# A change to a kernel

A Trainium2 kernel in raw Bass. Each change is traced through the code before it is run; then its result is given, and at the end why.

## The inputs

From the reference program:

~~~python
D_MODEL = 1024
BATCH = 1
SEQ = 1024
DEPTH = 1
DEC_BATCH = 8
DEC_SEQ = 16
PAST_LEN = 512
CHUNK = 64
N_META = 16
CONV_WIDTH = 3
CONV_DIM = D_MODEL
SB_HEADS = 8
SB_HEAD_DIM = D_MODEL // SB_HEADS
SB_DIM = SB_HEADS * SB_HEAD_DIM
Q_BLOCK = 128
EPS = 1e-6
SPLITS = (CONV_DIM, CONV_DIM, CONV_DIM, CONV_DIM, SB_DIM, SB_DIM, SB_DIM, SB_DIM, D_MODEL, D_MODEL)
IN_DIM = sum(SPLITS)
SPLIT_OFFSETS = [int(o) for o in np.cumsum(SPLITS)[:-1]]
kernel_name = "gated_conv_stickbreak_hybrid_step"
_drawn_inputs = setup_inputs
def setup_inputs(seed: int = 0) -> dict:
    key = jax.random.key(seed)
    ks = jax.random.split(key, 16)
    nrm = jax.random.normal
    f32 = jnp.float32
    return {
        "x_prompt": nrm(ks[0], (BATCH, SEQ, D_MODEL), f32),
        "x_sample": nrm(ks[1], (DEC_BATCH, DEC_SEQ, D_MODEL), f32),
        "cache_k": nrm(ks[2], (DEPTH, DEC_BATCH, PAST_LEN, SB_HEADS, SB_HEAD_DIM), f32),
        "cache_v": nrm(ks[3], (DEPTH, DEC_BATCH, PAST_LEN, SB_HEADS, SB_HEAD_DIM), f32),
        "state_conv": nrm(ks[4], (DEPTH, DEC_BATCH, CONV_WIDTH - 1, CONV_DIM), f32),
        "meta_tokens": nrm(ks[5], (N_META, D_MODEL), f32),
        "norm_g": 1.0 + 0.01 * nrm(ks[6], (DEPTH, D_MODEL), f32),
        "w_in": nrm(ks[7], (DEPTH, D_MODEL, IN_DIM), f32) * D_MODEL ** -0.5,
        "b_in": 0.01 * nrm(ks[8], (DEPTH, IN_DIM), f32),
        "q_norm_g": 1.0 + 0.01 * nrm(ks[9], (DEPTH, SB_HEAD_DIM), f32),
        "k_norm_g": 1.0 + 0.01 * nrm(ks[10], (DEPTH, SB_HEAD_DIM), f32),
        "conv_w": nrm(ks[11], (DEPTH, CONV_WIDTH, CONV_DIM), f32) * CONV_WIDTH ** -0.5,
        "w_conv_o": nrm(ks[12], (DEPTH, CONV_DIM, D_MODEL), f32) * CONV_DIM ** -0.5,
        "w_sb_o": nrm(ks[13], (DEPTH, SB_DIM, D_MODEL), f32) * SB_DIM ** -0.5,
        "w_o": nrm(ks[14], (DEPTH, D_MODEL, D_MODEL), f32) * D_MODEL ** -0.5,
    }
def setup_inputs(seed=0):
    import zlib
    import numpy as np
    out = dict(_drawn_inputs(seed))
    spreads = {}
    factors = {'norm_g': 3.89,
     'b_in': 4.118,
     'q_norm_g': 64.0,
     'k_norm_g': 24.748,
     'cache_k': 8.0,
     'cache_v': 8.0,
     'state_conv': 3.353}
    for name, (base, spread) in spreads.items():
        noise = np.random.default_rng([zlib.crc32(name.encode()), seed]).standard_normal(out[name].shape)
        drawn = base * np.exp(spread * noise) if base else spread * noise
        out[name] = __import__('jax').numpy.asarray(drawn.astype(out[name].dtype))
    for name, factor in factors.items():
        out[name] = (out[name] * factor).astype(out[name].dtype)
    return out
~~~

## The kernel

This version passes the check below. Parts that the changes do not touch are left out, as marked.

~~~python
from collections import namedtuple
from contextlib import ExitStack
import concourse.bass as bass
from concourse import mybir
F32 = mybir.dt.float32
F32R = mybir.dt.float32r
BF16 = mybir.dt.bfloat16
ALU = mybir.AluOpType
ACT = mybir.ActivationFunctionType
P = 128
D = 1024
KC = D // P
META, SEQ, NB, DS, PAST = 16, 1024, 8, 16, 512
HEADS, HD = 8, 128
PT = SEQ // P
SAMPLE0 = META + SEQ
TOK = SAMPLE0 + NB * DS
LIVE = TOK - META
TILES = PT + 2
# ... lines 20 to 22 left out
HIDDEN = -1e30
OFF = {n: i * D for i, n in enumerate(["B", "C", "h", "z_c", "q", "k", "v", "z_s", "g_c", "g_s"])}
# ... lines 25 to 30 stand in the diff
    return META + t * P, META + (t + 1) * P
def row(t, i, a, b):
    return t[:, bass.ds(i, 1), a:b].rearrange("p o n -> p (o n)")
# ... lines 34 to 43 left out
class Core:
    def __init__(self, nc, ctx):
        self.nc, self.ctx = nc, ctx
    def sem(self, name):
        return self.ctx.enter_context(self.nc.semaphore(name))
    def sb(self, ctx, name, shape, dt=F32):
        return ctx.enter_context(self.nc.sbuf_tensor(name, shape, dt))
HELD = {}
def hold(eng, sem, value):
    eng.wait_ge(sem, value)
    eng.sem_inc(HELD["waits_held"], 1)
class WeightTiles:
    def __init__(self, c, ctx, name, slots, per_round, after=None, rounds=0):
# ... lines 57 to 73 left out
    def load(self, sp, i, j, src):
        s = j % self.slots
        sp.wait_ge(self.lo_ok, self.count(i, j) + 1)
        sp.dma_start(self.raw[:, s, :, :], src).then_inc(self.raw_in[s], 16)
    def split_hi(self, act, i, j):
        s = j % self.slots
        loads = i * (self.per_round // self.slots) + (self.base + j) // self.slots + 1
        act.wait_ge(self.raw_in[s], 16 * loads)
        act.activation(self.hi[:, s, :, :], self.raw[:, s, :, :], ACT.Copy).then_inc(self.hi_ok, 1)
    def split_lo(self, pool, i, j):
        s = j % self.slots
        pool.wait_ge(self.hi_ok, self.count(i, j) + 1)
        pool.tensor_tensor(self.lo[:, s, :, :], self.raw[:, s, :, :], self.hi[:, s, :, :].bitcast(F32),
                           ALU.subtract).then_inc(self.lo_ok, 1)
    def ready(self, pe, i, j):
        pe.wait_ge(self.lo_ok, self.count(i, j) + 1 + self.slots)
    def product(self, pe, j, out, right, ks=range(KC)):
        s = j % self.slots
        return split_product(pe, out, (lambda k: self.hi[:, s, k, :], lambda k: self.lo[:, s, k, :]), right, ks)
# ... lines 93 to 97 left out
def front(c, d):
    w_cols = d["w_in"][0].rearrange("(k p) (n e) -> p k n e", p=P, e=P)
    co_cols = d["w_conv_o"][0].rearrange("(k p) (n e) -> p k n e", p=P, e=P)
    names = ["C", "h", "B", "z_c"]
    with ExitStack() as ctx:
# ... lines 103 to 108 left out
        with ExitStack() as conv:
# ... lines 110 to 129 left out
            yh = c.sb(conv, "y_c_hi", [P, KC, LIVE], F32R)
            yl = c.sb(conv, "y_c_lo", [P, KC, LIVE], F32R)
        gate = c.sb(ctx, "gate_c", [P, LIVE])
        outs = c.sb(ctx, "gates_out", [P, 2, LIVE])
# ... lines 134 to 147 left out
    yh_ok = c.sem("yh_ok")
    yl_ok = c.sem("yl_ok")
# ... lines 150 to 152 left out
    g_full = c.sem("gate_bank_full")
    g_ok = c.sem("gate_c_ok")
# ... lines 155 to 160 stand in the diff
    g_banks = [c.bank_o, c.bank_s, c.bank_z[:, 0:512]]
    rows = [META if t == META_TILE else P for t in NORM_ORDER]
    def source(t):
        if t == META_TILE:
            return d["meta_tokens"]
        if t == SAMPLE_TILE:
            return d["x_sample"].rearrange("b s d -> (b s) d")
# ... lines 168 to 173 stand in the diff
            return co_cols[:, :, bass.ds(b, 1), :]
        return w_cols[:, :, bass.ds(b + OFF["g_s" if j % 3 else "g_c"] // P, 1), :]
    def sync(sp, load_qkv, first_loads):
        def load_conv(i, j):
            w.load(sp, i, j, w_cols[:, :, bass.ds(i + OFF[names[j]] // P, 1), :])
# ... lines 179 to 202 left out
        def two_blocks(i, more):
            for b in range(2):
                if b == 0 or more:
                    load_gate(i, 3 * b + 3)
                    load_gate(i, 3 * b + 4)
                n = 2 * i + b
                if b and not more:
                    sp.wait_ge(yl_ok, 3 * KC)
                    load_qkv(sp, 0)
                sp.wait_ge(m_ok, 3 * n + 3)
                sp.dma_start(d["m1"][bass.ds(n, 1)].rearrange("o p n -> (o p) n"), outs[:, 0, :]).then_inc(m_stored, 16)
                if b == 0 or more:
                    load_gate(i, 3 * b + 5)
                else:
                    first_loads(sp)
                sp.wait_ge(s_ok, 3 * n + 3 + 3)
                sp.dma_start(d["sgate"][bass.ds(n, 1)].rearrange("o p n -> (o p) n"), outs[:, 1, :]).then_inc(s_stored, 16)
        for j in range(3):
            load_gate(0, j)
# ... lines 222 to 230 stand in the diff
    def gpsimd(pool):
        w.start_pool(pool)
# ... lines 233 to 238 left out
        for p, n in enumerate(rows):
            pool.wait_ge(squared, p + 1)
            pool.tensor_scalar(ms[0:n, p:p + 1], ss[0:n, p:p + 1], 1.0 / D, EPS,
                               ALU.mult, ALU.add).then_inc(mean_ok, 1)
# ... lines 243 to 270 left out
    def tensor(pe):
# ... lines 272 to 318 left out
        for j in range(1, 4):
            w.ready(pe, 0, j)
            for n in range(3):
                conv_chunk(0, j, n)
        with pe.Fori(1, KC) as i:
            for j in range(4):
                w.ready(pe, i, j)
                for n in range(3):
                    conv_chunk(i, j, n)
        pe.wait_ge(last_ok, 2 * KC)
# ... lines 329 to 345 stand in the diff
                        pe.wait_ge(m_ok, 3 * b + n + 1)
# ... lines 347 to 355 stand in the diff
            act.wait_ge(x_in[p % 4], 16 * (p // 4 + 1))
# ... lines 357 to 360 left out
        def hi(p):
            n, (c0, c1) = rows[p], tile_cols(NORM_ORDER[p])
            for j in range(2):
                act.wait_ge(turned, 2 * p + j + 1)
                act.activation(c.xh[:, 4 * j:4 * j + 4, c0:c1],
# ... lines 366 to 378 left out
        def one_conv(i, more):
            def rest_of_y(n):
                c0, c1 = CHL[n]
                hold(act, y_ok, 3 * i + n + 1)
                act.activation(row(yh, i, c0 - META, c1 - META),
                               yt[:, c0 - META:c1 - META], ACT.Copy).then_inc(yh_ok, 1)
# ... lines 385 to 391 left out
            for n, (c0, c1) in enumerate(CHL):
# ... lines 393 to 396 left out
                if n == 0:
                    if more:
                        w.split_hi(act, i + 1, 0)
                    else:
                        wg.split_hi(act, 0, 0)
                if n:
                    rest_of_y(n - 1)
            if more:
                w.split_hi(act, i + 1, 1)
            else:
                wg.split_hi(act, 0, 1)
            rest_of_y(2)
        act.wait_ge(small_out, 3)
# ... lines 410 to 441 stand in the diff
            dve.wait_ge(rstd_ok, p + 1)
            if p >= 3:
                dve.wait_ge(turned, 2 * (p - 2))
            dve.scalar_tensor_tensor(out=xn[0:n, p % 3, :], in0=xr[0:n, p % 4, :],
                                     scalar=rs[0:n, p:p + 1], in1=c.bank_z[0:n, 0:D],
                                     op0=ALU.mult, op1=ALU.mult).then_inc(normed, 1)
        def lo(p):
            n, (c0, c1) = rows[p], tile_cols(NORM_ORDER[p])
            for j in range(2):
                dve.wait_ge(hi_ok, 2 * p + j + 1)
                dve.tensor_tensor(c.xl[:, 4 * j:4 * j + 4, c0:c1],
                                  x_banks[p % 2][j][:, :].rearrange("p (k n) -> p k n", k=4)[:, :, 0:n],
                                  c.xh[:, 4 * j:4 * j + 4, c0:c1].bitcast(F32), ALU.subtract).then_inc(lo_ok, 1)
# ... lines 455 to 470 left out
        with dve.Fori(0, KC) as i:
# ... lines 472 to 483 left out
            dve.scalar_tensor_tensor(out=us[:, :, 2:DS + 2],
# ... lines 485 to 487 left out
                                     op0=ALU.add, op1=ALU.mult).then_inc(d_out, 1)
            dve.wait_ge(u_ok, 2 * i + 2)
            dve.wait_ge(d_out, 9 * i + 3 + 2)
            for r in range(3):
# ... lines 492 to 496 left out
                for dst, src in pairs:
                    if r == 0:
                        dve.tensor_scalar(dst, src, wr, None, ALU.mult).then_inc(tap_ok, 1)
                    else:
                        dve.scalar_tensor_tensor(out=dst, in0=src, scalar=wr, in1=dst,
                                                 op0=ALU.mult, op1=ALU.add).then_inc(tap_ok, 1)
# ... lines 503 to 507 left out
            for n, (c0, c1) in enumerate(CHL):
# ... lines 509 to 511 left out
                dve.scalar_tensor_tensor(out=t, in0=banks[q % 2][:, 0:c1 - c0], scalar=bias("B", i), in1=t,
                                         op0=ALU.add, op1=ALU.mult).then_inc(d_out, 1)
            for n, (c0, c1) in enumerate(CHL):
# ... lines 515 to 517 left out
                dve.scalar_tensor_tensor(out=sg[:, a:b], in0=banks[q % 2][:, 0:c1 - c0], scalar=bias("z_c", i),
                                         in1=sg[:, a:b], op0=ALU.add, op1=ALU.mult).then_inc(d_out, 1)
                dve.wait_ge(d_out, 9 * i + 7 + n + 2)
                dve.tensor_tensor(yt[:, a:b], sg[:, a:b], tap[:, a:b], ALU.mult).then_inc(y_ok, 1)
                dve.wait_ge(yh_ok, 3 * i + n + 1)
                dve.tensor_tensor(row(yl, i, a, b), yt[:, a:b],
                                  row(yh, i, a, b).bitcast(F32), ALU.subtract).then_inc(yl_ok, 1)
# ... lines 525 to 539 stand in the diff
        eng.wait_ge(s_ok, 3 * KC + 3)
    def all_stored(eng):
        eng.wait_ge(stored, 32)
        eng.wait_ge(m_stored, 16 * (KC + 1))
        eng.wait_ge(s_stored, 16 * (KC + 1))
# ... lines 545 to 548 left out
ORDER = [7, 6, 5, 4, "samples", 3, 2, 1, 0]
UNITS = len(ORDER)
SAMPLE_UNIT = ORDER.index("samples")
PROMPT_UNITS = UNITS - 1
FIRST_P, NPROJ = TILES + 1, TILES + 3
FIRST_T, NT, NGROUPS = TILES, 38, 14
QUADS, KEYS = 4, PAST // P
# ... lines 556 to 570 left out
def slot_steps(slot, nxt):
    before, after = [], []
# ... lines 573 to 578 left out
    if slot < UNITS + 1:
# ... lines 580 to 583 left out
        if slot == UNITS:
            after += [("o", 0), ("o", 1)]
        if slot >= 2 and nxt:
            after.append(("x", slot - 2))
# ... lines 588 to 594 stand in the diff
    order = [step for slot in range(UNITS + 1) for part in slot_steps(slot, nxt) for step in part]
    assert not nxt or len(order) == NT
    return {key: n for n, key in enumerate(order)}
def attention(c, d, buf, front_stored, following):
# ... lines 599 to 603 left out
    wz, w3, w3h, w3l, bias3, gain, qk, v = buf.wz, buf.w3, buf.w3h, buf.w3l, buf.bias3, buf.gain, buf.qk, buf.v
    qkn, junk, ss, ms, rs, half = buf.qkn, buf.junk, buf.ss, buf.ms, buf.rs, buf.half
# ... lines 606 to 612 stand in the diff
    proj_ok, proj_out = c.sem("proj_bank_full"), c.sem("proj_bank_out")
    t_full, t_out = c.sem("turn_bank_full"), c.sem("turn_bank_out")
# ... lines 615 to 626 left out
    zsig_ok = c.sem("z_sig_ok")
    y_ok, y_stored = c.sem("y_s_ok"), c.sem("y_s_stored")
# ... lines 629 to 634 stand in the diff
        n = plan[key]
        return FIRST_T + NT * h + n, c.bank_t[n % 2]
    def proj_bank(h, par, n):
        return FIRST_P + NPROJ * h + n, c.bank_p[(FIRST_P + par + n) % 2]
    def z_bank(h, par, n):
# ... lines 640 to 645 stand in the diff
        for h in range(HEADS):
            head(h, h % 2, h // 2, h + 1 < HEADS, h + 2 < HEADS)
    def load_qkv(sp, h, js=range(3)):
        for j in js:
            sp.dma_start(w3[:, :, j * P:(j + 1) * P], w_cols[:, :, head_block("qkv"[j], h), :]).then_inc(w3_in, 16)
# ... lines 651 to 655 left out
    def load_z(sp, h):
        sp.dma_start(wz.raw[:, 0, :, :], w_cols[:, :, head_block("z_s", h), :]).then_inc(wz.raw_in[0], 16)
# ... lines 658 to 662 left out
    def split_qkv_hi(act, h):
        act.wait_ge(w3_in, 48 * (h + 1))
        for j in range(4):
            k = slice(2 * j, 2 * j + 2)
            act.activation(w3h[:, k, :], w3[:, k, :], ACT.Copy).then_inc(w3_hi, 1)
    def first_splits(act):
        split_qkv_hi(act, 0)
    def sync(sp):
# ... lines 671 to 674 left out
        def load_v(h, j):
            src = cache_v[j // KEYS, j % KEYS]
            sp.dma_start(vc[j % KEYS // 2][:, j % 2, :, :], src[:, :, bass.ds(h, 1), :].rearrange("p c o d -> p c (o d)")
                         ).then_inc(v_in[j % KEYS], 16)
        def store(h, q, t):
# ... lines 680 to 685 left out
                dk, dv = (d[x][0, 0, c0:c1] for x in ("k_prompt", "v_prompt"))
            sp.dma_start(dk[:, bass.ds(h, 1), :].rearrange("t o d -> t (o d)"),
# ... lines 688 to 693 stand in the diff
                if j + 2 < NB or nxt:
                    hold(sp, t_full, turn_bank(h, plan, ("k", j))[0] + 1)
                    load_k(h if j + 2 < NB else h + 1, (j + 2) % NB)
            def next_values(j):
                if j < KEYS or nxt:
                    hold(sp, cache_values_ok, NB * h + j + 1)
# ... lines 700 to 706 stand in the diff
                if slot == 0 and nxt2:
                    sp.wait_ge(w3_lo, 4 * h + 8)
                    load_qkv(sp, h + 2)
                if slot == 1 and nxt2:
                    sp.wait_ge(wz.lo_ok, h + 2 + 1)
# ... lines 712 to 724 stand in the diff
                        next_values(KEYS * VALUE_SLOTS.index(slot) + n)
                if slot and nxt:
                    store(h + 1, 1 - par, slot - 1)
            if nxt:
                store(h + 1, 1 - par, TILES - 2)
                sp.wait_ge(y_ok, h + 1)
                sp.dma_start(d["ys"][bass.ds(h, 1)].rearrange("o p n -> (o p) n"), ot[:, :]).then_inc(y_stored, 16)
# ... lines 732 to 740 left out
        sp.wait_ge(w3_lo, 4)
        for t in range(TILES):
            store(0, 0, t)
            if t < 3:
                load_qkv(sp, 1, [t])
            if t == FIRST_Z_AFTER + 2:
# ... lines 747 to 752 stand in the diff
    def gpsimd(pool):
        def rstd(h, t):
            n, s = rows_of(t), t % 2
            a = 1 if t == META_TILE else 0
            hold(pool, sq_ok, TILES * h + t + 1)
            pool.tensor_scalar(ms[0:n, s, a:2], ss[0:n, s, a:2], 1.0 / HD, EPS, ALU.mult, ALU.add).then_inc(mean_ok, 1)
            pool.wait_ge(mean_ok, TILES * h + t + 1)
            pool.tensor_tensor(rs[0:n, s, a:2], ms[0:n, s, a:2], half[0:n, a:2], ALU.pow).then_inc(rstd_ok, 1)
        def split_qkv_lo(h):
            for j in range(4):
                k = slice(2 * j, 2 * j + 2)
                pool.wait_ge(w3_hi, 4 * h + j + 1)
                pool.tensor_tensor(w3l[:, k, :], w3[:, k, :], w3h[:, k, :].bitcast(F32),
                                   ALU.subtract).then_inc(w3_lo, 1)
        def head(h, par, pairs, nxt, nxt2):
            pool.wait_ge(t_out, FIRST_T + NT * h + 1)
            hold(pool, kq_ok, NB * h + 2)
# ... lines 770 to 772 left out
            if nxt:
                split_qkv_lo(h + 1)
                rstd(h + 1, 0)
                wz.split_lo(pool, h + 1, 0)
                for t in range(1, TILES):
# ... lines 778 to 790 stand in the diff
        pool.memset(qbd[:, :, :, :], 0.0).then_inc(half_ok, 1)
        pool.memset(at_meta[:, :, :], 0.0).then_inc(half_ok, 1)
# ... lines 793 to 795 left out
        for t in range(TILES):
            rstd(0, t)
            if t == FIRST_Z_AFTER:
                wz.split_lo(pool, 0, 0)
        all_heads(pool, head)
    def tensor(pe):
        def project(h, t, number, between=None):
            n, (c0, c1) = rows_of(t), tile_cols(t)
            a = P if t == META_TILE else 0
            num, bank = number
            pe.wait_ge(proj_out, num + 1)
            for j in range(4):
                if j == 2 and between:
                    between()
                if t == 0:
                    pe.wait_ge(w3_lo, 4 * h + j + 1)
                mm = split_product(pe, bank[0:n, a:3 * P], (lambda k: c.xh[:, k, c0:c1], lambda k: c.xl[:, k, c0:c1]),
                                   (lambda k: w3h[:, k, a:3 * P], lambda k: w3l[:, k, a:3 * P]), (2 * j, 2 * j + 1))
            mm.then_inc(proj_ok, 1)
        def turn_rows(h, t, number):
            n = rows_of(t)
            num, bank = number
# ... lines 818 to 820 left out
            else:
                pe.wait_ge(t_out, num + 1)
                pe.transpose(bank[:, 0:P], qkn[0:n, t % 2, 0:P], c.ident[0:n, 0:n])
            pe.transpose(bank[:, P:P + n], qkn[0:n, t % 2, P:2 * P], c.ident[0:n, 0:n]).then_inc(t_full, 1)
        def silu_gate(h, n, number, between=None):
            c0, c1 = CHL[n]
            num, bank = number
            if n == 0:
                wz.ready(pe, h, 0)
            pe.wait_ge(proj_out, num + 1)
            wz.product(pe, 0, bank[:, 0:c1 - c0], x_moving(c, c0, c1), range(KC - 2))
# ... lines 832 to 837 stand in the diff
                pe.matmul(c.bank_z[:, 0:P], qk[:, par, 0, SAMPLE0:TOK], qk[:, par, 1, SAMPLE0:TOK],
# ... lines 839 to 851 left out
            num, bank = turn_bank(h, plan, ("m", u))
            pe.wait_ge(t_out, num + 1)
            pe.matmul(bank[:, 0:META], q, qk[:, par, 1, 0:META], start=True, stop=True).then_inc(t_full, 1)
        def turn_cache(h, plan, j):
            num, bank = turn_bank(h, plan, ("k", j))
            pe.wait_ge(k_in[j % 2], 16 * (NB // 2 * h + j // 2 + 1))
            pe.wait_ge(t_out, num + 1)
# ... lines 859 to 870 left out
        def turn_a(h, par, plan, u, g):
            slot = (par + u) % 2
            num, bank = turn_bank(h, plan, ("a", u, g))
            if g == 0:
                pe.wait_ge(a_ok, UNITS * h + u + 1)
            pe.wait_ge(t_out, num + 1)
# ... lines 877 to 897 left out
        def cache_values(h, par, plan, j):
# ... lines 899 to 901 left out
            outs = [c.bank_s[32 * q:32 * (q + 1), s * P:(s + 1) * P] for q in range(QUADS)]
# ... lines 903 to 911 left out
        def turn_values(h, plan, s):
            num, bank = turn_bank(h, plan, ("o", s))
            pe.wait_ge(cache_values_out, h + 1)
            pe.wait_ge(t_out, num + 1)
            pe.transpose(bank[:, 0:P], os[:, s, :], c.ident[:, :]).then_inc(t_full, 1)
        def head(h, par, pairs, nxt, nxt2):
# ... lines 918 to 920 left out
            silu_gate(h, 1, z_bank(h, par, 1))
            pe.wait_ge(t_out, FIRST_T + NT * h + 2)
# ... lines 923 to 930 stand in the diff
                    scores(h, par, slot, plan)
                groups = len(value_groups(u))
                for g in range(min(groups, 2)):
# ... lines 934 to 941 stand in the diff
                        break
                    if step[0] == "k":
                        turn_cache(h, plan, step[1])
                    elif step[0] == "a":
                        turn_a(h, par, plan, u, step[2])
                    elif step[0] == "o":
# ... lines 948 to 978 left out
    def scalar(act):
# ... lines 980 to 986 left out
        def copy_rows(q, t, number):
            n, (c0, c1) = rows_of(t), tile_cols(t)
            num, bank = number
            act.wait_ge(t_full, num + 1)
            if t == META_TILE:
                act.activation(qk[:, q, 1, c0:c1], bank[:, P:P + n], ACT.Copy).then_inc(t_out, 1)
# ... lines 993 to 995 left out
        def sigmoids(slot, parts, first, second):
            for m, (dst, scale, sem) in enumerate([(keep, -SCALE, first), (beta, SCALE, second)]):
# ... lines 998 to 1001 left out
        def betas(h, par, u, plan):
            slot, w = (par + u) % 2, width(u)
            act.wait_ge(score_ok, UNITS * h + u + 1)
# ... lines 1005 to 1011 left out
            num, bank = turn_bank(h, plan, ("m", u))
            act.wait_ge(t_full, num + 1)
            sigmoids(slot, [(0, META, bank[:, 0:META])], None, t_out)
            sigmoids(slot, [(META, w, c.bank_z[:, 0:w - META])], keep_ok, beta_ok)
        def copy_cache_k(h, plan, b):
            num, bank = turn_bank(h, plan, ("k", b))
            act.wait_ge(t_full, num + 1)
            act.wait_ge(kq_ok, NB * h + b + 1)
            act.activation(kt[:, b % 2, :], bank[:, :], ACT.Copy).then_inc(t_out, 1)
        def copy_a(h, plan, u, g):
            items, gg = value_groups(u)[g], groups_before(u) + g
            num, bank = turn_bank(h, plan, ("a", u, g))
            act.wait_ge(t_full, num + 1)
            if u == SAMPLE_UNIT:
                a, n = (PAST, P) if items == ["new"] else (0, PAST)
                act.activation(ats[:, a:a + n], bank[:, 0:n], ACT.Copy).then_inc(t_out, 1)
# ... lines 1028 to 1033 left out
            act.activation(at[:, gg % 2, a:len(items) * P], bank[:, a:len(items) * P], ACT.Copy).then_inc(t_out, 1)
# ... lines 1035 to 1038 left out
        def copy_o(h, plan, s):
            num, bank = turn_bank(h, plan, ("o", s))
            act.wait_ge(t_full, num + 1)
# ... lines 1042 to 1044 left out
        def z_sigmoid(h, n, number):
            c0, c1 = CHL[n]
            num, bank = number
            hold(act, proj_ok, num + 1)
            act.activation(zs[:, c0 - META:c1 - META], bank[:, 0:c1 - c0], ACT.Sigmoid,
                           bias=c.bias[:, head_block("z_s", h)]).then_inc(zsig_ok, 1)
        def split_y_hi(k, src):
            act.activation(c.xh[:, k, 0:LIVE], src, ACT.Copy).then_inc(yh_ok, 1)
        def head(h, par, pairs, nxt, nxt2):
            plan = plans[nxt]
            def turned(step):
                if step[0] == "k":
                    copy_cache_k(h, plan, step[1])
                elif step[0] == "a":
                    copy_a(h, plan, step[1], step[2])
                elif step[0] == "o":
                    copy_o(h, plan, step[1])
                elif step[0] == "x":
                    copy_rows(1 - par, step[1], turn_bank(h, plan, step))
            turned(("k", 0))
            turned(("k", 1))
            if nxt:
# ... lines 1067 to 1083 stand in the diff
                for step in after:
                    if slot < UNITS or step[1] < TILES - 2:
# ... lines 1086 to 1088 left out
                if slot == 1 and nxt:
                    wz.split_hi(act, h + 1, 0)
# ... lines 1091 to 1096 stand in the diff
                turned(("x", TILES - 1))
                act.wait_ge(y_ok, h + 1)
                z_sigmoid(h + 1, 0, proj_bank(h, par, 2 + TILES))
            else:
                for n, (a, e) in enumerate(LIVE_CHUNKS):
                    act.wait_ge(y_ok, HEADS + n)
                    act.activation(c.xh[:, HEADS - 1, a:e], ot[:, a:e], ACT.Copy).then_inc(yh_ok, 1)
# ... lines 1104 to 1115 left out
    def vector(dve):
        def rows(h, q, pairs, t, number):
            n, s = rows_of(t), t % 2
            a = P if t == META_TILE else 0
            num, bank = number
            dve.wait_ge(proj_ok, num + 1)
# ... lines 1122 to 1127 left out
            dve.tensor_tensor(v[0:n, q, t, :], bank[0:n, 2 * P:3 * P], bias3[0:n, 2 * P:3 * P],
                              ALU.add).then_inc(proj_out, 1)
# ... lines 1130 to 1137 left out
        def sticks(h, par, u):
# ... lines 1139 to 1141 left out
            dve.tensor_tensor_scan(young_first, young_first, young_first, 1.0,
                                   ALU.mult, ALU.bypass).then_inc(scan_ok, 1)
            dve.wait_ge(scan_ok, n + 1)
            dve.wait_ge(beta_ok, n + 1 + 1)
            dve.tensor_tensor(beta[:, slot, 0:w - 1], beta[:, slot, 0:w - 1], keep[:, slot, 1:w],
                              ALU.mult).then_inc(a_ok, 1)
# ... lines 1148 to 1155 left out
        def z_silu(h, n, number):
            c0, c1 = CHL[n]
            z = zs[:, c0 - META:c1 - META]
            dve.wait_ge(zsig_ok, 3 * h + n + 1)
# ... lines 1160 to 1176 stand in the diff
                if nxt:
                    normalise(h + 1, slot - 1)
            dve.wait_ge(o_out, PROMPT_UNITS * h + PROMPT_UNITS + 1)
            dve.wait_ge(t_out, turn_bank(h, plan, ("o", 1))[0] + 1 + 2)
            for a, e in [(0, LIVE)] if nxt else LIVE_CHUNKS:
                dve.tensor_tensor(ot[:, a:e], zs[:, a:e], ot[:, a:e], ALU.mult).then_inc(y_ok, 1)
            if nxt:
                rows(h + 1, 1 - par, pairs + par, TILES - 1, proj_bank(h, par, 2 + TILES - 1))
                normalise(h + 1, TILES - 1)
                z_silu(h + 1, 0, proj_bank(h, par, 2 + TILES))
            else:
                for n, (a, e) in enumerate(LIVE_CHUNKS):
                    dve.wait_ge(yh_ok, HEADS + n)
                    dve.tensor_tensor(c.xl[:, HEADS - 1, a:e], ot[:, a:e], c.xh[:, HEADS - 1, a:e].bitcast(F32),
                                      ALU.subtract).then_inc(y_last_ok, 1)
        dve.sem_inc(proj_out, 2)
# ... lines 1193 to 1201 left out
    def y_split(eng):
        eng.wait_ge(yl_ok, HEADS - 1)
# ... lines 1204 to 1207 left out
def merge_and_output(c, d, e):
# ... lines 1209 to 1213 left out
    w, mh, ml, sg, m1, xt, yo = e.w, e.mh, e.ml, e.sg, e.m1, e.xt, e.yo
# ... lines 1215 to 1217 left out
    gated, summed = c.sem("so_gated"), c.sem("m_summed")
# ... lines 1219 to 1245 left out
    def sync(sp, parts_free):
        def load_parts(i, s):
            n = bass.ds(2 * i + s, 1)
            sp.dma_start(sg[:, s, :], d["sgate"][n].rearrange("o p n -> (o p) n")).then_inc(g_in[s], 16)
            sp.dma_start(m1[:, s, :], d["m1"][n].rearrange("o p n -> (o p) n")).then_inc(m_in[s], 16)
# ... lines 1251 to 1335 left out
    def tensor(pe, y_split, last_y_split):
        def merge_pair(i, first):
            for s in range(2):
                w.ready(pe, i, s)
                for n, (a, b) in enumerate(chunks):
                    out, y = so_banks[3 * s + n][:, 0:b - a], x_moving(c, a, b)
                    pe.wait_ge(gated, 6 * i + 3 * s + n + 1)
# ... lines 1343 to 1354 left out
        def product(n, kt):
            t, half = outputs[n]
            hi, lo = wo_parts(half * KC + kt)
            mm = split_product(pe, o_banks[n % PT][:, :],
                               (lambda k: mh[:, k, t * P:(t + 1) * P], lambda k: ml[:, k, t * P:(t + 1) * P]),
                               (lambda k: hi, lambda k: lo), [kt])
            if kt == KC - 1:
                mm.then_inc(full, 1)
        for half in range(2):
            for kt in range(KC):
# ... lines 1365 to 1367 left out
                for t in range(PT):
                    if kt == 0:
                        if half:
                            pe.wait_ge(added, t + 1)
                        elif t >= 2:
                            pe.wait_ge(gated, 6 * (ROUNDS - 1) + t - 2 + 1 + 6)
# ... lines 1374 to 1378 left out
    first = Group()
    first.weights, first.first_loads, first.first_splits, first.credits = w, first_loads, first_splits, credits
    return Programs(sync, gpsimd, tensor, scalar, vector), first
def late_buffers(c):
# ... lines 1383 to 1389 left out
    with ExitStack() as ctx:
# ... lines 1391 to 1399 left out
        b.w3 = c.sb(ctx, "wqkv_raw", [P, KC, 3 * P])
# ... lines 1401 to 1420 left out
        e.ml = c.sb(ctx, "m_lo", [P, KC, LIVE], F32R)
# ... lines 1422 to 1424 left out
    return b, e
# ... lines 1426 to 1431 stand in the diff
        HELD["waits_held"] = c.sem("waits_held")
        c.bank_z = ctx.enter_context(nc.psum_tensor("bank_z", [P, 2 * 512], F32))
        c.bank_s = ctx.enter_context(nc.psum_tensor("bank_s", [P, 512], F32))
# ... lines 1435 to 1440 left out
        c.xh = c.sb(ctx, "x_hi", [P, KC, TOK], F32R)
        c.xl = c.sb(ctx, "x_lo", [P, KC, TOK], F32R)
        first, front_done = front(c, d)
# ... lines 1444 to 1493 left out
~~~

## The check

Each version is built for the chip and then run in the instruction-level simulator with its race detector on. The run must end, and the outputs must be finite and agree with the reference within bounds. A version can fail by a data race, a semaphore race, a deadlock, NaN or inf, wrong values, a read of memory that it has not written, or a refusal by the build. The simulator fills memory that was never written with NaN and refuses most reads of bytes that still belong to an earlier tile.

## Change 1, to the kernel above

~~~diff
--- before.py
+++ after.py
@@ -25,6 +25,9 @@
 CH = [(0, META + 384), (META + 384, META + 768), (META + 768, TOK)]
 CHL = [(META, META + 384), (META + 384, META + 768), (META + 768, TOK)]
 LIVE_CHUNKS = [(a - META, e - META) for a, e in CHL]
+LATE = 384
+LATE_BLOCKS = 6
+LATE_PAIRS = LATE_BLOCKS // 2
 def tile_cols(t):
     if t == META_TILE:
         return 0, META
@@ -155,6 +158,7 @@
     m_ok = c.sem("m1_ok")
     s_ok = c.sem("gate_s_ok")
     m_stored, s_stored = c.sem("m1_stored"), c.sem("gate_s_stored")
+    yc_stored = c.sem("y_c_part_stored")
     x_banks = [c.bank_t, (c.bank_s, c.bank_o)]
     small_bank = c.bank_p[1]
     banks = [c.bank_p[0], c.bank_p[1]]
@@ -168,6 +172,10 @@
         return d["x_prompt"][0, t * P:(t + 1) * P, :]
     def bias(name, i):
         return c.bias[:, bass.ds(i + OFF[name] // P, 1)]
+    def gates_before(i, b, late):
+        if late:
+            return i * 16 + 8 * b
+        return 8 * LATE_BLOCKS + 9 * (2 * i + b - LATE_BLOCKS)
     def gate_tile(j, i):
         b = i + j // 3
         if j % 3 == 1:
@@ -222,9 +230,13 @@
         sp.wait_ge(last_out, 2)
         sp.dma_start(d["conv_prompt"][0, 0], last_rows[0:2, :]).then_inc(stored, 16)
         sp.dma_start(d["conv_sample"][0].rearrange("b j c -> (b j) c"), last_rows[2:18, :]).then_inc(stored, 16)
+        sp.wait_ge(yl_ok, 3 * KC)
+        sp.dma_start(d["yc"][0], yh[:, :, 0:LATE].bitcast(F32)).then_inc(yc_stored, 16)
+        sp.dma_start(d["yc"][1], yl[:, :, 0:LATE].bitcast(F32)).then_inc(yc_stored, 16)
         with sp.Fori(0, KC // 2 - 1) as i:
             two_blocks(i, True)
         two_blocks(KC // 2 - 1, False)
+        sp.wait_ge(yc_stored, 32)
         sp.wait_ge(stored, 32)
         sp.wait_ge(m_stored, 16 * (KC + 1))
         sp.wait_ge(s_stored, 16 * (KC + 1))
@@ -329,17 +341,19 @@
         for k in range(KC):
             mm = pe.transpose(c.bank_z[0:18, k * P:(k + 1) * P], last[:, k, :], c.ident[:, :])
         mm.then_inc(last_turned, 1)
-        def two_blocks(i, first):
+        def two_blocks(i, first, late):
             for j in range(6):
                 b = 2 * i + j // 3
                 wg.ready(pe, i, j)
                 for n, (c0, c1) in enumerate(CHL):
+                    if late and j % 3 == 1 and n == 0:
+                        continue
                     if j % 3 == 0:
                         if first and j == 0 and n == 2:
                             pe.wait_ge(last_out, 1)
                         pe.wait_ge(s_ok, 3 * b + n + 1)
                     elif j % 3 == 1:
-                        if first and j == 1 and n == 0:
+                        if first and j == 1 and n == 1:
                             pe.wait_ge(yl_ok, 3 * KC)
                         pe.wait_ge(g_ok, 3 * b + n + 1)
                     else:
@@ -347,9 +361,11 @@
                     right = x_moving(c, c0, c1) if j % 3 != 1 else (
                         lambda k: yh[:, k, c0 - META:c1 - META], lambda k: yl[:, k, c0 - META:c1 - META])
                     wg.product(pe, j, g_banks[n][:, 0:c1 - c0], right).then_inc(g_full, 1)
-        two_blocks(0, True)
-        with pe.Fori(1, KC // 2) as i:
-            two_blocks(i, False)
+        two_blocks(0, True, True)
+        with pe.Fori(1, LATE_PAIRS) as i:
+            two_blocks(i, False, True)
+        for i in range(LATE_PAIRS, KC // 2):
+            two_blocks(i, False, False)
     def scalar(act, first_splits):
         def square(p):
             n = rows[p]
@@ -410,32 +426,35 @@
         with act.Fori(0, KC - 1) as i:
             one_conv(i, True)
         one_conv(KC - 1, False)
-        def two_blocks(i, more):
+        def two_blocks(i, more, late):
             for b in range(2):
                 m = 2 * i + b
+                g0, n_co = gates_before(i, b, late), 2 if late else 3
                 def split(j):
                     if b == 0 or more or j < 3:
                         jj = 3 * b + j
                         wg.split_hi(act, *((i, jj) if jj < 6 else (i + 1, jj - 6)))
                 for n, (c0, c1) in enumerate(CHL):
-                    hold(act, g_full, 9 * m + n + 1)
+                    hold(act, g_full, g0 + n + 1)
                     act.activation(gate[:, c0 - META:c1 - META], g_banks[n][:, 0:c1 - c0], ACT.Sigmoid,
                                    bias=bias("g_c", m)).then_inc(g_ok, 1)
                 split(2)
-                act.wait_ge(g_full, 9 * m + 6)
+                act.wait_ge(g_full, g0 + 3 + n_co)
                 split(3)
                 if b and not more:
+                    act.wait_ge(yc_stored, 32)
                     first_splits(act)
                 act.wait_ge(s_stored, 16 * m + 16)
                 for n, (c0, c1) in enumerate(CHL):
-                    hold(act, g_full, 9 * m + 6 + n + 1)
+                    hold(act, g_full, g0 + 3 + n_co + n + 1)
                     act.activation(outs[:, 1, c0 - META:c1 - META], g_banks[n][:, 0:c1 - c0], ACT.Sigmoid,
                                    bias=bias("g_s", m)).then_inc(s_ok, 1)
                 split(4)
         act.wait_ge(yl_ok, 3 * KC)
-        with act.Fori(0, KC // 2 - 1) as i:
-            two_blocks(i, True)
-        two_blocks(KC // 2 - 1, False)
+        with act.Fori(0, LATE_PAIRS) as i:
+            two_blocks(i, True, True)
+        for i in range(LATE_PAIRS, KC // 2):
+            two_blocks(i, i + 1 < KC // 2, False)
     def vector(dve):
         def normalise(p):
             n = rows[p]
@@ -525,15 +544,24 @@
         dve.wait_ge(last_turned, 1)
         dve.tensor_copy(last_rows[:, 0:512], c.bank_z[0:18, 0:512]).then_inc(last_out, 1)
         dve.tensor_copy(last_rows[:, 512:1024], c.bank_z[0:18, 512:1024]).then_inc(last_out, 1)
-        with dve.Fori(0, KC) as i:
+        def gated(i, late):
+            g0 = 8 * i if late else 8 * LATE_BLOCKS + 9 * (i - LATE_BLOCKS)
             dve.wait_ge(m_stored, 16 * i + 16)
             for n, (c0, c1) in enumerate(CHL):
-                dve.wait_ge(g_full, 9 * i + 3 + n + 1)
                 dve.wait_ge(g_ok, 3 * i + n + 1)
+                if late and n == 0:
+                    dve.tensor_copy(outs[:, 0, 0:LATE], gate[:, 0:LATE]).then_inc(m_ok, 1)
+                    continue
+                dve.wait_ge(g_full, g0 + (2 if late else 3) + n + 1)
                 dve.tensor_tensor(outs[:, 0, c0 - META:c1 - META], g_banks[n][:, 0:c1 - c0],
                                   gate[:, c0 - META:c1 - META], ALU.mult).then_inc(m_ok, 1)
+        with dve.Fori(0, LATE_BLOCKS) as i:
+            gated(i, True)
+        for i in range(LATE_BLOCKS, KC):
+            gated(i, False)
     def y_c_used(eng):
-        eng.wait_ge(g_full, 9 * (KC - 1) + 6)
+        eng.wait_ge(g_full, gates_before(KC // 2 - 1, 1, False) + 6)
+        eng.wait_ge(yc_stored, 32)
     def conv_banks_read(eng):
         eng.wait_ge(d_out, 9 * KC + 2)
     def gate_banks_read(eng):
@@ -588,7 +616,6 @@
         if slot == UNITS and nxt:
             after += [("x", TILES - 2), ("x", TILES - 1)]
     return before, after
-LATE_Z = 3
 FIRST_Z_AFTER = 3
 Y_AGAIN = {3: [0], 4: [1, 2], 5: [3], 6: [4], 7: [5, 6]}
 def turn_plan(nxt):
@@ -606,7 +633,10 @@
     beta, keep, at, ats, kc, vc, kt = buf.beta, buf.keep, buf.at, buf.ats, buf.kc, buf.vc, buf.kt
     at_meta = buf.at_meta
     qbd, ot, zs, os = buf.qbd, buf.ot, buf.zs, buf.os
-    y_again = w3[:, :, :].rearrange("p k e -> p (k e)")
+    w3_flat = w3[:, :, :].rearrange("p k e -> p (k e)")
+    y_again = w3_flat[:, 0:2 * LIVE]
+    co_gate = [w3_flat[:, 2 * LIVE + s * LATE:2 * LIVE + (s + 1) * LATE] for s in range(2)]
+    co_cols = d["w_conv_o"][0].rearrange("(k p) (n e) -> p k n e", p=P, e=P)
     gain_in, half_ok = c.sem("gain_in"), c.sem("half_ok")
     w3_in, w3_hi, w3_lo = c.sem("wqkv_in"), c.sem("wqkv_hi_ok"), c.sem("wqkv_lo_ok")
     b3_in = c.sem("bias_qkv_in")
@@ -629,6 +659,9 @@
     y_in = [c.sem(f"y_s_in{s}") for s in range(2)]
     yh_ok, yl_ok = c.sem("y_s_hi_ok"), c.sem("y_s_lo_ok")
     y_last_ok = c.sem("last_y_s_lo_ok")
+    yc_in = c.sem("y_c_part_in")
+    co_gate_in = [c.sem(f"co_gate_in{s}") for s in range(2)]
+    co_stored = [c.sem(f"co_stored{s}") for s in range(2)]
     def rows_of(t):
         return META if t == META_TILE else P
     def turn_bank(h, plan, key):
@@ -640,6 +673,8 @@
         if n:
             return proj_bank(h, par, n - 1)
         return FIRST_P + NPROJ * h - 1, c.bank_p[(FIRST_P + par - 1) % 2]
+    def co_bank(b):
+        return proj_bank(HEADS - 1, (HEADS - 1) % 2, 2 + b)
     def head_block(name, h):
         return bass.ds(h + OFF[name] // P, 1)
     def all_heads(eng, head):
@@ -688,6 +723,14 @@
                          qkn[0:n, t % 2, P:2 * P]).then_inc(k_stored[t % 2], 16)
             sp.dma_start(dv[:, bass.ds(h, 1), :].rearrange("t o d -> t (o d)"),
                          v[0:n, q, t, :]).then_inc(v_stored[q], 16)
+        def load_co(b):
+            wz.load(sp, HEADS + b, 0, co_cols[:, :, bass.ds(b, 1), :])
+            if b >= 2:
+                sp.wait_ge(co_stored[b % 2], 16 * (b // 2))
+            sp.dma_start(co_gate[b % 2], d["m1"][b][:, 0:LATE]).then_inc(co_gate_in[b % 2], 16)
+        def store_co(b):
+            sp.wait_ge(proj_out, co_bank(b)[0] + 1 + 2)
+            sp.dma_start(d["m1"][b][:, 0:LATE], co_gate[b % 2]).then_inc(co_stored[b % 2], 16)
         def head(h, par, pairs, nxt, nxt2):
             plan = plans[nxt]
             def next_keys(j):
@@ -700,7 +743,17 @@
                     load_v(h if j < KEYS else h + 1, (j + KEYS) % NB)
             if nxt:
                 load_bias(sp, h + 1)
+            else:
+                sp.wait_ge(proj_ok, FIRST_P + NPROJ * (HEADS - 1) - 1)
+                sp.dma_start(w3h[:, :, :].bitcast(F32), d["yc"][0]).then_inc(yc_in, 16)
+                sp.dma_start(w3l[:, :, :].bitcast(F32), d["yc"][1]).then_inc(yc_in, 16)
+                sp.wait_ge(w3_lo, 4 * HEADS)
             for slot in range(UNITS):
+                if not nxt:
+                    if slot < LATE_BLOCKS:
+                        load_co(slot)
+                    if 2 <= slot < LATE_BLOCKS + 2:
+                        store_co(slot - 2)
                 if slot <= 3:
                     next_keys(2 * slot)
                     next_keys(2 * slot + 1)
@@ -712,13 +765,12 @@
                     load_z(sp, h + 2)
                 for k in [] if nxt else Y_AGAIN.get(slot, []):
                     if k == 0:
-                        sp.wait_ge(w3_lo, 4 * HEADS)
                         sp.wait_ge(y_stored, 16 * HEADS)
                     if k >= 2:
                         sp.wait_ge(yl_ok, k - 1)
                     sp.dma_start(y_again[:, (k % 2) * LIVE:(k % 2 + 1) * LIVE], d["ys"][k]).then_inc(y_in[k % 2], 16)
-                if slot == UNITS - 4 and not nxt:
-                    sp.wait_ge(proj_ok, FIRST_P + NPROJ * (HEADS - 1))
+                if slot == LATE_BLOCKS + 1 and not nxt:
+                    sp.wait_ge(proj_ok, co_bank(LATE_BLOCKS - 1)[0] + 1)
                     following.first_loads(sp)
                 for n in range(KEYS):
                     if slot in VALUE_SLOTS:
@@ -747,6 +799,8 @@
                 sp.wait_ge(wz.lo_ok, 1 + 1)
                 load_z(sp, 1)
         all_heads(sp, head)
+        for s in range(2):
+            sp.wait_ge(co_stored[s], 16 * (LATE_BLOCKS // 2))
         for s in range(2):
             sp.wait_ge(k_stored[s], 16 * (HEADS * TILES // 2 + 1))
             sp.wait_ge(v_stored[s], 16 * (HEADS * TILES // 2 + 1))
@@ -778,13 +832,15 @@
                     rstd(h + 1, t)
             else:
                 following.weights.start_pool(pool)
-                for k in range(HEADS - 1):
-                    pool.wait_ge(yh_ok, k + 1)
-                    pool.tensor_tensor(c.xl[:, k, 0:LIVE], y_again[:, (k % 2) * LIVE:(k % 2 + 1) * LIVE],
-                                       c.xh[:, k, 0:LIVE].bitcast(F32), ALU.subtract).then_inc(yl_ok, 1)
-                    if k == HEADS - 4:
-                        following.weights.split_lo(pool, 0, 0)
-                        following.weights.split_lo(pool, 0, 1)
+                for slot in range(UNITS):
+                    for k in Y_AGAIN.get(slot, []):
+                        pool.wait_ge(yh_ok, k + 1)
+                        pool.tensor_tensor(c.xl[:, k, 0:LIVE], y_again[:, (k % 2) * LIVE:(k % 2 + 1) * LIVE],
+                                           c.xh[:, k, 0:LIVE].bitcast(F32), ALU.subtract).then_inc(yl_ok, 1)
+                    if slot < LATE_BLOCKS:
+                        wz.split_lo(pool, HEADS + slot, 0)
+                following.weights.split_lo(pool, 0, 0)
+                following.weights.split_lo(pool, 0, 1)
         wz.start_pool(pool)
         front_stored.y_c_used(pool)
         pool.memset(half[:, :], -0.5).then_inc(half_ok, 1)
@@ -832,6 +888,13 @@
             if between:
                 between()
             wz.product(pe, 0, bank[:, 0:c1 - c0], x_moving(c, c0, c1), range(KC - 2, KC)).then_inc(proj_ok, 1)
+        def late_product(b):
+            num, bank = co_bank(b)
+            if b == 0:
+                pe.wait_ge(yc_in, 32)
+            wz.ready(pe, HEADS + b, 0)
+            pe.wait_ge(proj_out, num + 1)
+            wz.product(pe, 0, bank[:, 0:LATE], (lambda k: w3h[:, k, :], lambda k: w3l[:, k, :])).then_inc(proj_ok, 1)
         def scores(h, par, u, plan):
             pe.wait_ge(beta_ok, UNITS * h + u + 1)
             if u == SAMPLE_UNIT:
@@ -923,8 +986,7 @@
             scores(h, par, 0, plan)
             cache_scores(h, plan, 0)
             cache_scores(h, plan, 1)
-            if nxt:
-                silu_gate(h, 2, z_bank(h, par, 2))
+            silu_gate(h, 2, z_bank(h, par, 2))
             for slot in range(1, UNITS + 1):
                 u = slot - 1
                 if slot < UNITS:
@@ -934,8 +996,8 @@
                     turn_a(h, par, plan, u, g)
                 if nxt:
                     project(h + 1, u, proj_bank(h, par, 2 + u))
-                elif slot == LATE_Z:
-                    silu_gate(h, 2, z_bank(h, par, 2))
+                elif slot <= LATE_BLOCKS:
+                    late_product(slot - 1)
                 weighed = 0
                 for step in slot_steps(slot, nxt)[1]:
                     if slot == UNITS and step[0] == "x" and step[1] >= TILES - 2:
@@ -1067,17 +1129,16 @@
                 split_qkv_hi(act, h + 1)
             z_sigmoid(h, 1, z_bank(h, par, 1))
             betas(h, par, 0, plan)
-            if nxt:
-                z_sigmoid(h, 2, z_bank(h, par, 2))
+            z_sigmoid(h, 2, z_bank(h, par, 2))
+            if not nxt:
+                wz.split_hi(act, HEADS, 0)
             for slot in range(1, UNITS + 1):
                 before, after = slot_steps(slot, nxt)
                 if slot < UNITS:
                     betas(h, par, slot, plan)
                 for step in before:
                     turned(step)
-                if slot == LATE_Z and not nxt:
-                    z_sigmoid(h, 2, z_bank(h, par, 2))
-                if slot == UNITS - 3 and not nxt:
+                if slot == UNITS - 1 and not nxt:
                     following.first_splits(act)
                 if slot == UNITS:
                     copy_values(h)
@@ -1091,6 +1152,9 @@
                 for k in [] if nxt else Y_AGAIN.get(slot, []):
                     act.wait_ge(y_in[k % 2], 16 * (k // 2 + 1))
                     split_y_hi(k, y_again[:, (k % 2) * LIVE:(k % 2 + 1) * LIVE])
+                if slot < LATE_BLOCKS and not nxt:
+                    act.wait_ge(proj_ok, co_bank(slot - 1)[0] + 1)
+                    wz.split_hi(act, HEADS + slot, 0)
             if nxt:
                 turned(("x", TILES - 2))
                 squares(h + 1, TILES - 1)
@@ -1160,17 +1224,21 @@
             dve.scalar_tensor_tensor(out=z, in0=number[1][:, 0:c1 - c0],
                                      scalar=c.bias[:, head_block("z_s", h)], in1=z,
                                      op0=ALU.add, op1=ALU.mult).then_inc(proj_out, 1)
+        def late_gate(b):
+            num, bank = co_bank(b)
+            dve.wait_ge(co_gate_in[b % 2], 16 * (b // 2 + 1))
+            dve.wait_ge(proj_ok, num + 1)
+            dve.tensor_tensor(co_gate[b % 2], bank[:, 0:LATE], co_gate[b % 2], ALU.mult).then_inc(proj_out, 1)
         def head(h, par, pairs, nxt, nxt2):
             plan = plans[nxt]
             z_silu(h, 1, z_bank(h, par, 1))
             sticks(h, par, 0)
-            if nxt:
-                z_silu(h, 2, z_bank(h, par, 2))
+            z_silu(h, 2, z_bank(h, par, 2))
             for slot in range(1, UNITS + 1):
                 if slot < UNITS:
                     sticks(h, par, slot)
-                if slot == LATE_Z and not nxt:
-                    z_silu(h, 2, z_bank(h, par, 2))
+                if not nxt and slot <= LATE_BLOCKS:
+                    late_gate(slot - 1)
                 if nxt:
                     rows(h + 1, 1 - par, pairs + par, slot - 1, proj_bank(h, par, 2 + slot - 1))
                 take_o(h, slot - 1)
@@ -1426,6 +1494,7 @@
 def build(nc, d):
     d["m1"] = nc.dram_tensor("m_part_scratch", (KC, P, LIVE), F32).ap()
     d["sgate"] = nc.dram_tensor("gate_scratch", (KC, P, LIVE), F32).ap()
+    d["yc"] = nc.dram_tensor("y_c_scratch", (2, P, KC, LATE), F32).ap()
     d["ys"] = nc.dram_tensor("y_s_scratch", (HEADS, P, LIVE), F32).ap()
     with ExitStack() as ctx:
         c = Core(nc, ctx)
~~~

### Trace

1. The hunks, in order.
- Constants: `LATE = 384`, `LATE_BLOCKS = 6`, `LATE_PAIRS = 3`.
- Front: adds semaphore `yc_stored` and helper `gates_before`; sync stores `yh`/`yl` columns 0:384 into `d["yc"]` and waits for it at the end.
- Front tensor: skips the n=0 conv-out product in six blocks; `yl_ok` wait moves to n==1.
- Front scalar: renumbered `g_full` waits, `yc_stored` wait before `first_splits`.
- Front vector: `gated`, with a copy of `gate` for the skipped chunk; `y_c_used` changes.
- Attention: `LATE_Z` removed, `co_gate` carved from `w3`, semaphores `yc_in`, `co_gate_in`, `co_stored`, function `co_bank`.
- Attention sync: `load_co`, `store_co`, reload of `w3h`/`w3l`, moved `following.first_loads`, final `co_stored` waits.
- Pool: splits interleaved by slot. Tensor: `late_product`. Scalar: splits of `wz`. Vector: `late_gate`. Build: DRAM `yc`.

2. Do the front counts agree? A late block issues 3 + 2 + 3 = 8 products. Block 0 starts at 0, block 3 (i=1, b=1) at 16+8=24, block 5 at 40; block 6 at 48, block 7 at 57. Scalar's conv-out wait `g0 + 3 + n_co` is 5 for block 0 and 63 for block 7. Vector's `g0 + 2 + n + 1` gives 4 and 5 for n=1, 2, the first and second conv-out product. The counts match the issue order on PE.

3. Is bank 0 free in a late block when the g_s product arrives? PE waits `m_ok, 3 * b + n + 1`; that count comes from `dve.tensor_copy(outs[:, 0, 0:LATE], gate[:, 0:LATE])`, which waited `g_ok`. So the sigmoid has read the bank and the copy has read `gate`. The next sigmoid into `gate` sits behind g_s products, hence behind this copy too. PE's first read of y_c is now n==1, which carries `yl_ok, 3 * KC`.

4. Can the y_c store be overtaken? Sync waits `yl_ok`, full count, before reading both halves; every yl write follows its `yh_ok`. `act.wait_ge(yc_stored, 32)` guards the write of `w3h`; Pool uses `y_c_used`. `first_loads(sp)` in the last front block stands behind the `m_ok` wait, with no wait of its own on `yc_stored`. Its destinations and their addresses are in omitted lines, so an overlap cannot be established.

5. Do the attention aliases fit? `w3` has 8*384 = 3072 columns. `y_again` takes 0:2304, and `co_gate` takes 2304:2688 and 2688:3072, ending exactly at 3072. `w3h` and `w3l` have shape [128, 8, 384], matching `d["yc"][0]`. Sync's `w3_lo, 4 * HEADS` precedes the loads of `co_gate`, so both splits have read raw `w3`.

6. Is `w3h` still needed when yc overwrites it? FIRST_P = 11 and NPROJ = 13. Head 7's last row projection has number 11 + 78 + 11 = 100, so it is complete at `proj_ok` 101. The wait is `FIRST_P + NPROJ * (HEADS - 1) - 1` = 101. The overwrite is ordered behind that projection.

7. Bank numbers: `co_bank(b)` is 11 + 91 + 2 + b, so 104 for b=0 and 109 for b=5. The z chunks of head 7 are 101, 102, 103, so numbering stays contiguous. The seed `dve.sem_inc(proj_out, 2)` makes `num + 1 + 2` in `store_co` exactly that gate's completion.

8. Weight rounds: `load_co(0)` is round 8 of `wz`. `split_hi(HEADS)` follows `z_sigmoid(h, 2, ...)`, whose hold proves PE finished round 7. Later rounds wait `proj_ok` for the preceding `co_bank`. Pool waits on `hi_ok`. Rounds 8 to 13 are split once each by both engines.

9. Can sync advance through head 7? The loop body is:
`if slot < LATE_BLOCKS: load_co(slot)` and then `if 2 <= slot < LATE_BLOCKS + 2: store_co(slot - 2)`.
Slot 0: `load_co(0)`, no `co_stored` wait, no store.
Slot 1: `load_co(1)`, likewise no store.
Slot 2: `load_co(2)` comes first. It loads weights, then executes `sp.wait_ge(co_stored[b % 2], 16 * (b // 2))`, which is `co_stored[0] >= 16`.

10. Who supplies that 16? The only increment printed is in `store_co`: `.then_inc(co_stored[b % 2], 16)`. For parity 0 the first is `store_co(0)`, issued by sync at slot 2, after `load_co(2)`. It lies behind the blocked wait on the same instruction stream. Slots 0 and 1 fail the test `2 <= slot`, so no earlier store exists.

11. Could a seed supply it? The two semaphores are new, created by `c.sem(f"co_stored{s}")`, and no added line seeds them. The closing wait is `16 * (LATE_BLOCKS // 2)` = 48, exactly the three stores per parity (b = 0, 2, 4), with no allowance for a seed. Other seeded counters carry an extra term, such as `16 * (HEADS * TILES // 2 + 1)`. The value is therefore 0 when sync reaches the wait.

12. What follows from the stuck wait? The gate load for b=2 is never issued, so vector's `late_gate(2)` waits for `co_gate_in[0] >= 32` for ever. Sync also never issues the y reloads, from slot 3 on, or `following.first_loads`. Scalar's `y_in` wait at slot 3 and the final program then stop too. The middle trip b=3 would have the same shape: parity 1 needs `store_co(1)`, placed at slot 3 after `load_co(3)`. A different schedule changes nothing, since the cycle lies within one program order.

13. Remaining places. `late_gate` multiplies one PSUM operand by one SBUF operand into SBUF, which is legal on Vector. With `silu_gate(h, 2, ...)` moved early, the writes of `c.xh` from slot 3 come after its hold. Pool's `following.weights.split_lo` waits for scalar's slot 8 splits, an order with no cycle of its own.

14. Weighing. The possible overlap of step 4 rests on omitted lines and cannot be counted. The wait of steps 9 to 11 is certain on every schedule: sync waits for a store that it issues only after that wait. The forecast is a deadlock in head 7, slot 2, before any wrong value could be compared.

Verdict before the run: it deadlocks (chance of passing: 3 in 100).

### Result

The version deadlocked.

~~~text
DeadlockException: Deadlock detected!
simulate(): machine quiescent with 17 timeline(s) still parked — deadlock:
  core 0 I-12385: parked on SemWait { wait: SyncWait { sync_type: semaphore, id: 182, ant_name: Some("turn_bank_full"), wait_mode: sem_ge_imm, wait_value: Some(291), wait_reg: None }, receive_overhead_ns: 4 }
  core 0 I-14031: parked on SemWait { wait: SyncWait { sync_type: semaphore, id: 219, ant_name: Some("co_gate_in0"), wait_mode: sem_ge_imm, wait_value: Some(32), wait_reg: None }, receive_overhead_ns: 11 }
  core 0 I-1852: parked on SemWait { wait: SyncWait { sync_type: semaphore, id: 215, ant_name: Some("y_s_hi_ok"), wait_mode: sem_ge_imm, wait_value: Some(1), wait_reg: None }, receive_overhead_ns: 35 }
  core 0 I-9463: parked on SemWait { wait: SyncWait { sync_type: semaphore, id: 203, ant_name: Some("cache_k_in0"), wait_mode: sem_ge_imm, wait_value: Some(512), wait_reg: None }, receive_overhead_ns: 12 }
[cut]
~~~

## Trying a fix

Steps 9 to 12 of the trace found this fault. The message's I-14031 waits for `co_gate_in0` at 32, the gate load of `load_co(2)`, never issued because its `co_stored[0]` wait precedes `store_co(0)`. The store must precede the load within each slot.

~~~diff
--- before.py
+++ after.py
@@ -751,8 +751,8 @@
             for slot in range(UNITS):
                 if not nxt:
+                    if 2 <= slot < LATE_BLOCKS + 2:
+                        store_co(slot - 2)
                     if slot < LATE_BLOCKS:
                         load_co(slot)
-                    if 2 <= slot < LATE_BLOCKS + 2:
-                        store_co(slot - 2)
                 if slot <= 3:
                     next_keys(2 * slot)
~~~

At slot 2, `store_co(0)` needs only late gate 0, fed by `load_co(0)` and slot 1 work whose loads are already issued; its 16 then releases `load_co(2)`. Later slots repeat the pattern, and each parity still ends at 48. The remaining risk is a fault hidden behind the deadlock: `following.first_loads` may touch bytes of `co_gate` that a store still reads, which depends on omitted addresses. No printed line shows such an overlap, so a pass is more likely. Chance of passing: 77 in 100.

The patched version passed the check.

The pass confirms the order fault and shows no further one behind it; step 4's doubt and the forecast's overlap risk, both resting on left-out lines, are settled for the simulator only, since the patched version was not run on a chip. It cures the fault and keeps the whole change. In slots 2 to 5 the weight load now also waits for `late_gate(slot - 2)`; putting stores 0 to 3 inside `load_co`, between `wz.load` and the gate load, and leaving the last two at slots 6 and 7, would avoid that.

## Why change 1 failed

The rule is program order on one engine: a wait whose only supplier that engine issues later can never end. It comes from `load_co(slot)` standing ahead of `store_co(slot - 2)` in sync's loop. Before the change, sync had no `co_gate` buffers to recycle in head 7, so neither line existed.

A chip would hang too (not run): the Trainium skill's page on DMA has the issuing sequencer, not the DMA engines, wait on the semaphore before dispatch.

The trace in hindsight. The trace's forecast was right, and by the real cause. The deciding steps 9 to 11 hold. Step 12 is incomplete: it omits the keys of slot 2, whose load stands behind the blocked wait and on which PE is parked, and its "Scalar's `y_in` wait at slot 3" is likely never reached, since the 291 wait likely holds that engine first. Step 4 rested on left-out lines; the patched version keeps that store and those loads, and its pass settles the doubt for the simulator only.

To carry over. When loads and stores that recycle two buffers are added to one engine's loop, run the first reuse trip in issue order and check that the store a load waits for is issued earlier on that engine.
